# A change to a kernel

A Trainium2 kernel in raw Bass. Each change is traced through the code before it is run; then its result is given, and at the end why.

## The inputs

From the reference program:

~~~python
D_MODEL = 1024
BATCH = 1
SEQ = 256
DEPTH = 1
RET_HEADS = 4
RET_QK_DIM = 128
RET_V_DIM = 256
RET_CHUNK = 128
RET_QK_W = RET_HEADS * RET_QK_DIM
RET_V_W = RET_HEADS * RET_V_DIM
NA_HEADS = 8
NA_HEAD_DIM = 64
NA_W = NA_HEADS * NA_HEAD_DIM
GRID_W = 64
NA_WIN_ROWS = 8
NA_WIN_COLS = 16
NA_Q_BLOCK_COLS = 16
NA_K_BLOCK_COLS = 32
NA_REL_ROWS = 2 * NA_WIN_ROWS - 1
NA_REL_COLS = 2 * NA_WIN_COLS - 1
D_FF = 2816
RMS_EPS = 1e-6
ROPE_BASE = 10000.0
NEG_INF = -1e30
MIX_SPLITS = (RET_QK_W, RET_QK_W, RET_V_W, RET_V_W, NA_W, NA_W, NA_W, D_MODEL, D_MODEL)
MIX_IN_W = sum(MIX_SPLITS)
DEPTH_2 = 2
N_MIXERS = 2
N_MOBA_LAYERS = (DEPTH_2 + 1) // 2
N_DIFF_LAYERS = DEPTH_2 // 2
MOBA_HEAD_DIM = 64
MOBA_HEADS = D_MODEL // MOBA_HEAD_DIM
MOBA_BLOCK = 256
MOBA_TOPK = 3
MOBA_Q_CHUNK = 16
DIFF_HEAD_DIM = 64
DIFF_HEADS = D_MODEL // (2 * DIFF_HEAD_DIM)
DIFF_Q_BLOCK = 128
D_FF_2 = 4 * D_MODEL
ROPE_THETA = 500000.0
MOBA_ROT = MOBA_HEAD_DIM // 4
LN_EPS = 1e-5
def setup_inputs(seed=0):
    out = dict(first_inputs(seed))
    for name, value in second_inputs(seed + 1).items():
        if name != "x":
            out[name + "_2"] = value
    return out
def setup_inputs(seed=0):
    import zlib
    import numpy as np
    out = dict(_drawn_inputs(seed))
    spreads = {}
    factors = {'na_rel_bias': 8.0,
     'ffn2_post_norm': 3.357,
     'diff_lam_q1_2': 5.783,
     'diff_lam_k1_2': 4.168,
     'diff_lam_k2_2': 3.695,
     'diff_subln_g_2': 8.0}
    for name, (base, spread) in spreads.items():
        noise = np.random.default_rng([zlib.crc32(name.encode()), seed]).standard_normal(out[name].shape)
        drawn = base * np.exp(spread * noise) if base else spread * noise
        out[name] = __import__('jax').numpy.asarray(drawn.astype(out[name].dtype))
    for name, factor in factors.items():
        out[name] = (out[name] * factor).astype(out[name].dtype)
    return out
~~~

## The kernel

This version passes the check below. Parts that the changes do not touch are left out, as marked.

~~~python
from contextlib import ExitStack
import math
import numpy as np
import concourse.bass as bass
from concourse import mybir
ALU = mybir.AluOpType
ACT = mybir.ActivationFunctionType
AX = mybir.AxisListType
F32 = mybir.dt.float32
F32R = mybir.dt.float32r
U32 = mybir.dt.uint32
I32 = mybir.dt.int32
P = 128
SEQ = 256
NT = SEQ // P
D = 1024
KD = D // P
BANK = 512
# ... lines 19 to 128 left out
def two_blocks_kernel(nc, d, out):
    with ExitStack() as ctx:
# ... lines 131 to 133 left out
            return ctx.enter_context(nc.semaphore(name))
        def at(name, shape, offset):
            return nc.alloc_sbuf_tensor_at(name, shape, F32R, offset=offset)
        w_base = (nc.sbuf_base + 31) // 32 * 32
        w_raw = sb("w_raw", [P, RING, UNIT])
        lo_w = at("lo_w", [P, RING, UNIT], w_base)
        hi_w = sb("hi_w", [P, RING, UNIT], F32R)
        x = sb("x", [P, NT, D])
        xT_both = sb("xT", [P, KD, 2, SEQ], F32R)
        xT_hi, xT_lo = xT_both[:, :, 0, :], xT_both[:, :, 1, :]
        hT_hi = sb("hT_hi", [P, 4, SEQ], F32R)
        hT_lo = sb("hT_lo", [P, 4, SEQ], F32R)
        aux = sb("aux", [P, 4096])
        piece_acc = sb("piece_acc", [P, 2, BANK])
        piece_sums = sb("piece_sums", [P, 16 * N_PIECE])
        area_base = (nc.sbuf_base + 31) // 32 * 32
        area = sb("area", [P, 13824])
        hT2_hi = at("hT2_hi", [P, 4, SEQ], area_base + 4 * 8192)
        hT2_lo = at("hT2_lo", [P, 4, SEQ], area_base + 4 * 9216)
        ident = sb("ident", [P, P])
        quad = sb("quad", [P, P])
        table_in = sb("table_in", [P, 8])
        ln_eps = sb("ln_eps", [P, 1])
        root = sb("root", [P, NT])
        half_var = sb("half_var", [P, NT])
        vec_cols = sb("vec_cols", [P, 96])
        adab_cols = sb("adab_cols", [P, 96])
        mod_cols = sb("mod_cols", [P, 96])
        c_act = sb("c_act", [P, KD])
        aff_a = sb("aff_a", [P, 4, KD])
        aff_b = sb("aff_b", [P, 4, KD])
        decay = sb("decay", [P, 2 * RET_H])
        dk = sb("dk", [P, 6, 2 * RET_H])
        lam = sb("lam", [P, 4])
        subln = sb("subln", [P, P])
        na_mask = sb("na_mask", [P, GRID])
        sq = sb("sq", [P, NT, 2])
        rstd = sb("rstd", [P, NT])
        sq_x = sb("sq_x", [P, NT])
        rstd_x = sb("rstd_x", [P, NT])
        newton = sb("newton", [P, 4, 4 * NT])
        moments = sb("moments", [P, NT, 2])
        head_sq = sb("head_sq", [P, 4, NT])
        head_rstd = sb("head_rstd", [P, 4 * NT])
        head_eps = sb("head_eps", [P, 4, NT])
        head_root = sb("head_root", [P, 2, 2 * NT])
        shift = sb("shift", [P, NT])
        top = sb("top", [P, 2, 2, NT])
        total = sb("total", [P, 4, 4])
        inv = sb("inv", [P, 4])
        bst = sb("bst", [P, NT, 2, 6])
        last = sb("last", [P, 8])
        rel_dram = nc.dram_tensor("rel_scratch", (REL_USED * NA_H, GRID * P), F32, kind="Internal").ap()
        head_dram = nc.dram_tensor("head_scratch", (10, 32, 32, P), F32, kind="Internal").ap()
        na_dram = nc.dram_tensor("na_scratch", (NA_SENT, 16, 32, P), F32, kind="Internal").ap()
        p_dram = nc.dram_tensor("weights_scratch", (P_SENT, 24, 32, P), F32, kind="Internal").ap()
        mod_dram = nc.dram_tensor("mod_scratch", (96, P), F32, kind="Internal").ap()
        ps = ctx.enter_context(nc.psum_tensor("ps", [P, 8 * BANK], F32))
        def bank(b, n=1):
            return ps[:, b * BANK:(b + n) * BANK]
        def part(off, n, t=None):
            v = area[:, off:off + n]
            return v if t is None else v.rearrange("p (t n) -> p t n", t=t)
        act_s = part(0, NT * MLP_B, NT)
        hid = part(1024, NT * MLP_B, NT)
        zt = part(2048, NT * D, NT)
# ... lines 200 to 206 stand in the diff
        nv = part(6144, 1024, NT)
        y_nat = part(7168, 2048, NT)
        silu_rg = [part(0, 1024, NT), part(1024, 1024, NT)]
        stage = [part(7168, 1024, NT), part(8192, 1024, NT)]
        bias = [part(10240, 512, NT), part(10752, 512, NT)]
        scr = [part(11264 + 512 * i, 512) for i in range(5)]
        ret_probs, decays = scr[0:2], scr[2:4]
        decay_tmp = scr[4]
        na_scores, na_probs = scr[0], scr[1:3]
        na_probsT = [part(2048 + 512 * h, 512) for h in range(4)] + scr[3:5] + [part(9216 + 512 * h, 512) for h in range(2)]
        na_turned_P = [aux[:, 3072 + 512 * i:3584 + 512 * i] for i in range(2)]
        late_queries, late_turned = [part(0, 1024), part(1024, 1024)], [part(8192, 1024), part(3072, 1024)]
        q2T = [v.rearrange("p (t c n) -> p c t n", c=4, t=NT) for v in late_queries]
        moba_k2T = [part(2048, 1024, 4), part(3072, 1024, 4)]
        diff_k2T = [aux[:, 3072:4096].rearrange("p (c n) -> p c n", c=4), moba_k2T[1]]
        v2 = part(4096, 2048, NT)
        stage2 = [part(6144, 1024, NT), part(7168, 1024, NT)]
        o2 = part(8192, 2048, NT)
        probs = [part(10240, 768), part(11008, 768)]
        moba_probsT = part(11776, 768)
        moba_sent = [part(9216, 768), aux[:, 3072:3840], part(8192, 768), part(9216, 768)]
        probs_w, diff_probsT = part(11776, 384), part(12160, 384)
        rope2_t = [part(12544 + 128 * i, 128, NT) for i in range(4)]
        causal = part(13056, 3 * P)
        rot2 = part(13440, 4 * 8 * ROT).rearrange("p (c t n) -> p c t n", c=2, t=NT)
        vec_rows, later_rows, adab_rows = area[0:32, 0:P], area[0:64, 4608:4608 + P], area[0:96, 4608 + P:4608 + 2 * P]
        rel = area[0:REL_USED * NA_H, 11264 - P:11264]
        mod_rows = piece_acc[0:96, 0, 0:P]
        row_a, row_g, row_b = (aux[:, i * D:(i + 1) * D] for i in range(3))
        ffn_hT = [(hT_hi, hT_lo, 0), (hT_hi, hT_lo, 2), (hT2_hi, hT2_lo, 0)]
        mlp_hT = [(hT_hi, hT_lo, 0), (hT2_hi, hT2_lo, 0)]
        turned_hT = [(hT_hi, hT_lo, 0), (hT_hi, hT_lo, 2), (hT2_hi, hT2_lo, 0), (hT2_hi, hT2_lo, 2)]
        turned_lo, turned_sum, turned_sq = part(0, 512, 2), part(512, 512, 2), part(1024, 512, 2)
        relu_t = [aux[:, 1024 + 512 * i:1536 + 512 * i] for i in range(2)]
        rot1 = aux[:, 2048:2304].rearrange("p (c t n) -> p c t n", c=2, t=NT)
        rope1_t = [aux[:, 2304 + 256 * i:2560 + 256 * i] for i in range(4)]
        row_ffn = part(12288, D)
        lam_in, lam_prod = part(4096, 4 * HD, 4), part(4096 + 4 * HD, HD)
        ada_mlp = part(4096, 2 * UNIT)
        squares_of = aux[:, 3584:4096].rearrange("p (t n) -> p t n", t=NT)
        quarter_f32 = [aux[:, 3072:3584], aux[:, 3584:4096]]
        sq_dump = part(0, 4 * BANK, 4)
        head_squares = piece_acc[:, 1, :].rearrange("p (t n) -> p t n", t=NT)
        w_landed = [sem(f"w_landed{i}") for i in range(RING)]
        w_hi, w_lo, w_used = sem("w_hi"), sem("w_lo"), sem("w_used")
        act_done, hid_done = sem("act_done"), sem("hid_done")
        hidT, hidT_hi, hidT_lo = sem("hidT"), sem("hidT_hi"), sem("hidT_lo")
        up_low, up_sum, up_sq = sem("up_low"), sem("up_sum"), sem("up_squared")
        turned_hi_done, turned_lo_done = sem("turned_hi"), sem("turned_lo")
        part_done = sem("part_done")
        sq_done = sem("sq_done")
        shift_done = sem("shift_done")
        x_quarter, z_quarter = sem("x_quarter"), sem("z_quarter")
        xT_done, xT_out, xT_lo_done = sem("xT_done"), sem("xT_out"), sem("xT_lo_done")
        var_done, root_done = sem("var_done"), sem("root_done")
        xT_pair, xT_lo_pair = sem("xT_pair"), sem("xT_lo_pair")
        z_half, xT_half = sem("z_half"), sem("xT_half")
        third_part_taken = sem("third_part_taken")
        xT_hi_pair, xT_hi_done = sem("xT_hi_pair"), sem("xT_hi_done")
        norm_in, norm_root = sem("norm_in"), sem("norm_root")
        chunksT = sem("chunksT")
        ch_act, ch_lo = sem("ch_act"), sem("ch_lo")
        x_new = sem("x_new")
        xsq_done, rstd_x_done = sem("xsq_done"), sem("rstd_x_done")
        proj_out = sem("proj_out")
        rot_done, headT, headT_out = sem("rot_done"), sem("headT"), sem("headT_out")
        head_turned, head_saved, head_landed = sem("head_turned"), sem("head_saved"), sem("head_landed")
# ... lines 274 to 499 left out
        def _(pe):
# ... lines 501 to 835 left out
            def ret_scores(h):
                pe.wait_ge(head_landed, 2 * 16)
# ... lines 838 to 856 left out
            def na_scores_of(pair):
                pe.wait_ge(head_landed, 4 * 16)
# ... lines 859 to 1080 left out
        def _(act):
# ... lines 1082 to 1272 left out
                split_hi(u0 + 31)
                turned_hi(N_TURN - 1)
                split_hi(u0 + 32)
                if u0 == U_MLP1:
                    split_hi(u0 + 33)
                    split_hi(u0 + 34)
            act.dma_start(ident[:, :], d["ident"]).then_inc(ld_ident, 16)
            act.dma_start(vec_rows[0:KD, :], d["ffn1_pre_norm"].rearrange("o (k p) -> (o k) p", p=P)).then_inc(ld_gain, 16)
            act.wait_ge(table_zero, 2)
            act.activation(table_in[:, 1:2], table_in[:, 0:1], ACT.Copy)
            f1 = vec_cols[:, C_F1:C_F1 + KD]
            act.wait_ge(vec_out, 1)
            act.wait_ge(xT_done, 1)
            for c in (2, 3):
                src = ps[:, first_chunk(c):first_chunk(c) + P]
                act.activation(xT_hi[:, c, tile(0)], src, ACT.Copy, scale=f1[:, c:c + 1]).then_inc(first_x_hi, 1)
            act.wait_ge(first_landed, 32)
            for k in range(2):
                cols = slice(k * BANK, (k + 1) * BANK)
                act.activation(hi_w[:, 0, cols], w_raw[:, 0, cols], ACT.Copy).then_inc(first_hi, 1)
            act.wait_ge(w_landed[0], 32)
            for k, done in ((2, first_hi), (3, w_hi)):
                cols = slice(k * BANK, (k + 1) * BANK)
                act.activation(hi_w[:, 0, cols], w_raw[:, 0, cols], ACT.Copy).then_inc(done, 1)
            quarter_out(0, 0, 1, f1)
            quarter_out(0, 1, 1, f1)
            act.wait_ge(w_landed[ring_slot(1)], landed(1))
            for k in range(2):
                cols = slice(k * BANK, (k + 1) * BANK)
                act.activation(hi_w[:, 1, cols], w_raw[:, 1, cols], ACT.Copy).then_inc(first_hi, 1)
            act.activation(hi_w[:, 1, UNIT // 2:UNIT], w_raw[:, 1, UNIT // 2:UNIT], ACT.Copy).then_inc(w_hi, 1)
            split_hi(2)
            for t in range(NT):
                x_squares(-1, t)
            for u in range(3, AHEAD):
                split_hi(u)
            act.wait_ge(vec_out, 2)
            act.activation(c_act[:, :], vec_cols[:, C_C:C_C + KD], ACT.Silu).then_inc(c_done, 1)
            swiglu(U_FFN1, B_FFN1, 1, small_vectors)
            after_rms(S_FFN1, U_MIX, vec_cols[:, C_MIX:C_MIX + KD])
            def mix_out(b):
                name, j = MIX_BLOCKS[b]
                act.wait_ge(w_used, U_MIX + 2 * b + 2)
                if b == 0:
                    act.wait_ge(rstd_x_done, 2)
                if b in (2, 3):
                    act.wait_ge(head_turned, b - 1)
                if name == "rg" and j == 0:
                    act.wait_ge(ret_s, RET_H)
                if name == "gr":
                    act.wait_ge(gated, 2)
                if name == "gn":
                    act.wait_ge(ret_y, RET_H)
                    act.wait_ge(at_o, 4)
                func = {"rg": ACT.Silu, "gr": ACT.Sigmoid, "gn": ACT.Sigmoid}.get(name, ACT.Copy)
                col = slice(j * BANK, (j + 1) * BANK)
                for t in range(NT):
                    dst = {"rq": stage[0][:, t, :], "rk": stage[1][:, t, :], "nq": stage[0][:, t, :],
                           "nk": stage[1][:, t, :], "rv": v_nat[:, t, col], "nv": nv[:, t, :],
                           "rg": silu_rg[j][:, t, :], "gr": g_ret[:, t, col], "gn": g_na[:, t, col]}[name]
                    ins = act.activation(dst, bank(4 + 2 * (b % 2) + t), func, scale=rstd_x[:, t:t + 1])
                ins.then_inc(proj_out, 1)
            u = U_MIX
            for slot in range(2 * N_MIX):
                if slot % 2 == 0 and slot >= 2:
                    mix_out(slot // 2 - 1)
# ... lines 1339 to 1345 stand in the diff
                    act.wait_ge(ret_y, h + 1)
                    act.wait_ge(ret_sq, h)
                    if h >= 2:
                        act.wait_ge(ret_out, h - 1)
                    for t in range(NT):
                        off = (2 + h % 2) * BANK + t * RET_DV
                        ins = act.activation(squares_of[:, t, :], ps[:, off:off + RET_DV], ACT.Square,
                                             accum_out=head_sq[:, h % 2, t:t + 1])
                    ins.then_inc(ret_sq, 1)
                if slot in (5, 6, 10, 11):
                    h = (5, 6, 10, 11).index(slot)
                    act.wait_ge(exponent_done, h + 1)
                    act.activation(decays[h % 2], decays[h % 2], ACT.Exp).then_inc(decay_done, 1)
                if 0 <= slot - 15 < NA_H:
                    h = slot - 15
                    act.wait_ge(at_m, h + 1)
                    if h >= 2:
                        act.wait_ge(na_turned, h - 1)
                    for t in range(NT):
                        ins = act.activation(na_probs[h % 2][:, t * SEQ:(t + 1) * SEQ], na_scores[:, t * SEQ:(t + 1) * SEQ],
                                             ACT.Exp, scale=-1.0, bias=top[:, 0, 0, t:t + 1],
                                             accum_out=total[:, h % 2, t:t + 1])
                    ins.then_inc(at_e, 1)
                for pair in {21: (0,), 23: (1,), 25: (2, 3)}.get(slot, ()):
                    off = NA_BANK[pair] * BANK
                    act.wait_ge(at_o, 2 * pair + 2)
                    act.activation(hT_hi[:, pair, :], ps[:, off:off + SEQ], ACT.Copy).then_inc(ch_act, 1)
                split_hi(u + slot + AHEAD)
            mix_out(N_MIX - 1)
            for j in range(2):
# ... lines 1376 to 1382 stand in the diff
                split_hi(u + slot + AHEAD)
            chunk_his(CH_MERGED, 4, lambda k: 6 * BANK + k * SEQ, hT_hi, 0)
            for slot in range(2 * N_MIX + 5, 2 * N_MIX + 7):
                split_hi(u + slot + AHEAD)
            chunk_his(CH_MERGED + 4, 4, lambda k: k * SEQ, xT_hi, 4)
            split_hi(U_FFN2 + 1)
            after_rms(S_MIX, U_FFN2, vec_cols[:, C_F2:C_F2 + KD])
            swiglu(U_FFN2, B_FFN2, 3)
            after_rms(S_FFN2, U_MOBA, aff_a[:, 0, :], aff_b[:, 0, :])
            def attention(u0, pb, hb, ab, ch_o, diff):
                tb = ab - P_SENT - NA_SENT
                k2T = diff_k2T if diff else moba_k2T
                def project_out(b):
                    name, j = QKV_BLOCKS[b]
                    n = 2 * j + (name == "k")
                    act.wait_ge(w_used, u0 + 2 * b + 2)
                    if n == 2 and name == "q":
                        act.wait_ge(head_turned, 6 + hb // 2 + 1)
                    if n == 3 and name == "k":
                        act.wait_ge(headT, hb // 2 + 1)
                    for t in range(NT):
                        dst = v2[:, t, j * BANK:(j + 1) * BANK] if name == "v" else stage2[n % 2][:, t, :]
                        ins = act.activation(dst, bank(4 + 2 * (b % 2) + t), ACT.Copy)
                    ins.then_inc(proj_out, 1)
                def weights_out(c):
                    act.wait_ge(at_t, tb + c + 1)
                    if not diff and c == P_SENT:
                        act.wait_ge(p_saved, 64 * P_SENT)
                    act.wait_ge(at_o, ab + c)
                    n = 3 * P if diff else 6 * P
                    dst = diff_probsT if diff else moba_probsT
                    act.activation(dst[:, 0:n], ps[:, 2 * BANK:2 * BANK + n], ACT.Copy).then_inc(at_p, 1)
                def exps(c):
                    act.wait_ge(at_m, ab + c + 1)
                    if diff and c >= 4:
                        act.wait_ge(at_w, c - 3)
                    elif not diff and c >= 4:
                        act.wait_ge(at_shares, c - 3)
                    for e in range(2):
                        for t, cols in enumerate([slice(0, P), slice(P, 3 * P)]):
                            pr = probs[c % 2][:, e * 3 * P:(e + 1) * 3 * P][:, cols]
                            ins = act.activation(pr, pr, ACT.Exp, scale=-1.0, bias=top[:, c % 2, e, t:t + 1],
                                                 accum_out=total[:, c % 4, 2 * e + t:2 * e + t + 1])
                    ins.then_inc(at_e, 1)
                def squares(c):
                    act.wait_ge(at_o, ab + c + 1)
                    act.wait_ge(at_sq, c)
                    act.wait_ge(at_out, c)
                    for t in range(NT):
                        off = 3 * BANK + SEQ + t * P
                        ins = act.activation(head_squares[:, t, 0:P], ps[:, off:off + P], ACT.Square,
                                             accum_out=head_sq[:, c % 4, t:t + 1])
                    ins.then_inc(at_sq, 1)
                def modulation_rows(n):
                    act.wait_ge(mod_T, n + 1)
                    rows, off = (32, 3 * BANK + SEQ) if n else (64, 3 * BANK)
                    act.activation(mod_rows[0:rows, :], ps[0:rows, off:off + P], ACT.Copy).then_inc(mod_row, 1)
                def norm_root_of(n):
                    act.wait_ge(norm_in, n + 1)
                    act.activation(head_root[:, n, :], head_sq[:, 2 * n:2 * n + 2, :].rearrange("p c t -> p (c t)"),
                                   ACT.Sqrt, scale=1.0 / P).then_inc(norm_root, 1)
                def pair_his(n):
                    base = PAIR_BANK[n] * BANK
                    chunk_his(ch_o + 2 * n, 2, lambda k: base + k * SEQ, xT_hi, 2 * n)
                def output_hi(c):
                    act.wait_ge(at_o, ab + c + 1)
# ... lines 1449 to 1545 left out
        def _(vec):
# ... lines 1547 to 1830 left out
            def swiglu(u0, b0, first, p0, n_pieces, between=None, sums=None):
# ... lines 1832 to 1847 left out
                for i in range(N_FF - 2):
# ... lines 1849 to 1851 left out
                    if piece is not None and i > 0:
                        piece_half(piece, 0, aux)
                    hidden_lo(b, i, 2, ffn_hT[i % 3])
                    if piece is not None and i == 0:
                        piece_half(piece, 0, aux)
                    if piece is not None:
                        piece_half(piece, 1, aux)
# ... lines 1859 to 2040 left out
            for slot in range(2 * N_MIX):
# ... lines 2042 to 2065 left out
                    if h < NA_SENT:
                        vec.wait_ge(na_shares, h + 1)
                        if h >= 2:
                            vec.wait_ge(na_saved, 64 * (h - 1))
                        vec.transpose(na_turned_P[h % 2].rearrange("p (m t k) -> p m t k", m=NT, t=NT),
                                      na_probs[h % 2].rearrange("p (t m k) -> p m t k", m=NT, t=NT))\
                           .then_inc(na_turned, 1)
                if slot == 4:
                    later_vectors()
                if slot in (2, 4):
                    n = slot // 2 - 1
                    vec.wait_ge(proj_out, PB_MIX + n + 1)
                    if n == 1:
                        vec.wait_ge(rot_done, 1)
                    for t in range(NT):
                        rows = stage[n][:, t, :].rearrange("p (h c n) -> p h c n", h=RET_H, c=2)
                        a, b = rows[:, :, 0, :], rows[:, :, 1, :]
                        cos, sin = (rot1[:, i, t, :].unsqueeze(1).broadcast_to([P, RET_H, 64]) for i in range(2))
                        tm = [rope1_t[i].rearrange("p (h n) -> p h n", h=RET_H) for i in range(4)]
                        vec.tensor_tensor(tm[0], a, cos, ALU.mult)
                        vec.tensor_tensor(tm[1], b, sin, ALU.mult)
                        vec.tensor_tensor(tm[2], a, sin, ALU.mult)
                        then(vec.tensor_tensor(tm[3], b, cos, ALU.mult))
                        vec.tensor_tensor(a, tm[0], tm[1], ALU.subtract)
                        ins = vec.tensor_tensor(b, tm[2], tm[3], ALU.add)
                        if t == 0:
                            then(ins)
                    ins.then_inc(rot_done, 1)
                if slot in (2, 4, 6, 8):
                    n = slot // 2 - 1
                    vec.wait_ge(proj_out, PB_MIX + n + 1)
                    if n < 2:
                        vec.wait_ge(rot_done, n + 1)
                    if n >= 1:
                        vec.wait_ge(head_saved, 64 * n)
                    vec.transpose(turned, stage[n % 2].rearrange("p t n -> p (t n)")).then_inc(head_turned, 1)
                if 0 <= slot - 9 < RET_H:
                    h = slot - 9
                    vec.wait_ge(ret_s, h + 1)
                    vec.wait_ge(decay_done, h + 1)
                    if h >= 2:
                        vec.wait_ge(ret_y, h - 1)
                    vec.scalar_tensor_tensor(out=ret_probs[h % 2], in0=bank(h % 2), scalar=RET_DK ** -0.5,
                                             in1=decays[h % 2], op0=ALU.mult, op1=ALU.mult).then_inc(ret_p, 1)
                if slot in (5, 6, 10, 11):
                    h = (5, 6, 10, 11).index(slot)
                    if h >= 2:
                        vec.wait_ge(ret_p, h - 1)
                    then(vec.tensor_scalar(decay_tmp, relu_t[0], decay[:, h:h + 1], None, ALU.mult))
                    vec.scalar_tensor_tensor(out=decays[h % 2], in0=relu_t[1], scalar=decay[:, RET_H + h:RET_H + h + 1],
                                             in1=decay_tmp, op0=ALU.mult, op1=ALU.add).then_inc(exponent_done, 1)
                if 0 <= slot - 11 < RET_H:
                    h = slot - 11
                    vec.wait_ge(ret_sq, h + 1)
                    rsqrt(head_rstd[:, 0:NT], head_sq[:, h % 2, :], NT, 1.0 / RET_DV, RMS_EPS)
                    for t in range(NT):
                        off = (2 + h % 2) * BANK + t * RET_DV
                        ins = vec.tensor_scalar(y_nat[:, t, h * RET_DV:(h + 1) * RET_DV], ps[:, off:off + RET_DV],
                                                head_rstd[:, t:t + 1], None, ALU.mult)
                    ins.then_inc(ret_out, 1)
                if slot in (16, 18):
                    j = slot // 2 - 8
                    vec.wait_ge(proj_out, PB_MIX + 8 + j)
                    vec.wait_ge(ret_out, RET_H)
                    col = slice(j * BANK, (j + 1) * BANK)
                    vec.tensor_tensor(y_nat[:, :, col], y_nat[:, :, col], silu_rg[j], ALU.mult).then_inc(gated, 1)
# ... lines 2132 to 2139 stand in the diff
                    vec.wait_ge(ch_act, CH_NA + pair + 1)
                    vec.tensor_tensor(hT_lo[:, pair, :], ps[:, off:off + SEQ], hT_hi[:, pair, :].bitcast(F32),
                                      ALU.subtract).then_inc(ch_lo, 1)
                split_lo(U_MIX + slot + AHEAD)
            def both(first):
                return bank(first, 2).rearrange("p (t n) -> p t n", t=NT)
            u = U_MIX + 2 * N_MIX
            cols = [slice(0, BANK), slice(BANK, 2 * BANK)]
# ... lines 2148 to 2154 stand in the diff
            split_lo(u + AHEAD)
            for n in range(2):
                vec.wait_ge(w_used, u + n + 1)
                vec.wait_ge(proj_out, PB_MIX + N_MIX)
                vec.tensor_tensor(g_na[:, :, cols[n]], g_na[:, :, cols[n]], both(6 - 2 * n), ALU.mult)\
                   .then_inc(half_merged, 1)
                split_lo(u + n + 1 + AHEAD)
            split_lo(u + 3 + AHEAD)
            def merge(n):
                vec.wait_ge(w_used, u + 4 + 2 * n)
                vec.wait_ge(half_merged, n + 1)
                then(vec.tensor_tensor(g_ret[:, :, cols[n]], g_ret[:, :, cols[n]], both(2 * n), ALU.mult))
                vec.tensor_tensor(g_ret[:, :, cols[n]], g_ret[:, :, cols[n]], g_na[:, :, cols[n]], ALU.add)\
                   .then_inc(merged, 1)
            merge(0)
            split_lo(u + 4 + AHEAD)
            chunk_los(CH_MERGED, 4, lambda k: 6 * BANK + k * SEQ, hT_hi, hT_lo, 0)
            split_lo(u + 5 + AHEAD)
            merge(1)
            split_lo(u + 6 + AHEAD)
            chunk_los(CH_MERGED + 4, 4, lambda k: k * SEQ, xT_hi, xT_lo, 4)
            split_lo(u + 7 + AHEAD)
            after_rms(S_MIX, U_FFN2, row_a, 1.0)
            swiglu(U_FFN2, B_FFN2, 0, PIECES[0], PIECES[1], sums=first_modulation)
            after_rms(S_FFN2, U_MOBA, row_ffn, 0.5)
            def attention(u0, pb, hb, ab, ch_o, diff):
                tb = ab - P_SENT - NA_SENT
                k2T = diff_k2T if diff else moba_k2T
                def rotate(n):
                    buf = stage2[n % 2]
                    vec.wait_ge(proj_out, pb + 3 * (n // 2) + n % 2 + 1)
                    if n == 0:
                        vec.wait_ge(ld_tab, 16 * 5)
                    vec.wait_ge(rot_done, hb + 2 + n)
                    rows = buf.rearrange("p t (h n) -> p t h n", n=HD)
                    a, b = rows[:, :, :, 0:ROT], rows[:, :, :, ROT:2 * ROT]
                    cos, sin = (rot2[:, i, :, :].rearrange("p t (h n) -> p t h n", n=ROT) for i in range(2))
                    tm = [r.rearrange("p t (h n) -> p t h n", n=ROT) for r in rope2_t]
                    vec.tensor_tensor(tm[0], a, cos, ALU.mult)
                    vec.tensor_tensor(tm[1], b, sin, ALU.mult)
                    vec.tensor_tensor(tm[2], a, sin, ALU.mult)
                    then(vec.tensor_tensor(tm[3], b, cos, ALU.mult))
                    vec.tensor_tensor(a, tm[0], tm[1], ALU.subtract)
                    vec.tensor_tensor(b, tm[2], tm[3], ALU.add).then_inc(rot_done, 1)
                    if n in (0, 2):
                        vec.wait_ge(rot_done, hb + 2 + n + 1)
                        vec.transpose(late_turned[n // 2], buf.rearrange("p t n -> p (t n)")).then_inc(head_turned, 1)
                def heads_out(n):
                    if n in (0, 2):
                        return
                    vec.wait_ge(headT, hb // 2 + n // 2 + 1)
                    vec.tensor_copy(k2T[n // 2], bank(0, 2).rearrange("p (c n) -> p c n", c=4)).then_inc(headT_out, 1)
                def scores(c):
                    vec.wait_ge(at_s, ab + c + 1)
                    if c >= 1:
                        vec.wait_ge(at_e, ab + c - 1)
                    if diff and c >= 2:
                        vec.wait_ge(at_w, c - 1)
                    elif not diff and 2 <= c < P_SENT + 2:
                        vec.wait_ge(p_turned, c - 1)
                    elif not diff and c >= 2:
                        vec.wait_ge(at_t, tb + c - 1)
                    for e in range(2):
                        for t, cols in enumerate([slice(0, P), slice(P, 3 * P)]):
                            ins = vec.tensor_tensor_reduce(
                                out=probs[c % 2][:, e * 3 * P:(e + 1) * 3 * P][:, cols], in0=bank(e)[:, cols],
# ... lines 2221 to 2383 left out
            after_ln(S_MLP1, U_DIFF)
            attention(U_DIFF, PB_DIFF, 4, NA_H + 8, CH_DIFF_O, True)
            after_ln(S_DIFF, U_MLP2)
            mlp(U_MLP2, B_MLP2, T_MLP2, S_DIFF)
            finish()
        @block.gpsimd
        def _(pool):
            def vector(dst, src):
                pool.dma_start(dst, src).then_inc(ld_vec2, 16)
            pool.memset(rel[:, :], 0.0).then_inc(rel_zero, 1)
            pool.wait_ge(first_landed, 32)
            for col, name in ((C_MIX, "mix_pre_norm"), (C_F2, "ffn2_pre_norm"), (C_C, "c_2")):
                pool.dma_start(vec_rows[col:col + KD, :], d[name].rearrange("o (k p) -> (o k) p", p=P)).then_inc(ld_vec, 16)
            def const(dst, src):
                pool.dma_start(dst, src).then_inc(ld_const, 16)
            def row(dst, src):
                pool.dma_start(dst, src.to_broadcast([P, D])).then_inc(ld_row, 16)
            ada = [d["ada_w_2"][layer].rearrange("(k p) n -> p k n", p=P) for layer in range(2)]
            def modulation(p0, n, buf):
                for p in range(p0, p0 + n):
                    layer, i = p // (N_PIECE // 2), p % (N_PIECE // 2)
                    for half in range(2):
                        if p >= 1:
                            pool.wait_ge(mod_step, KD * (p - 1) + 4 * half + 4)
                        dst = buf[:, half * UNIT:(half + 1) * UNIT].rearrange("p (k n) -> p k n", k=4)
                        pool.dma_start(dst, ada[layer][:, 4 * half:4 * half + 4, i * BANK:(i + 1) * BANK])\
                            .then_inc(mod_landed[half], 16)
            pool.wait_ge(w_lo, AHEAD)
            const(decay[:, 0:RET_H], d["ret_decay_fwd"].to_broadcast([P, RET_H]))
            const(decay[:, RET_H:2 * RET_H], d["ret_decay_bwd"].to_broadcast([P, RET_H]))
            for i, name in enumerate(("diff_lam_q1_2", "diff_lam_k1_2", "diff_lam_q2_2", "diff_lam_k2_2")):
                const(lam_in[:, i, :], d[name].to_broadcast([P, HD]))
            const(subln[:, :], d["diff_subln_g_2"].to_broadcast([P, P]))
            const(na_mask[:, :], d["na_mask"])
            const(quad[:, :], d["quad"])
            vector(later_rows[0:32, :], d["ln_g_2"].rearrange("l j (k p) -> (l j k) p", p=P))
            vector(later_rows[32:64, :], d["ln_b_2"].rearrange("l j (k p) -> (l j k) p", p=P))
            vector(adab_rows[:, :], d["ada_b_2"].rearrange("l (k p) -> (l k) p", p=P))
            pool.wait_ge(w_lo, RING + 1)
            modulation(0, 4, aux)
            row(row_ffn, d["ffn1_post_norm"])
            modulation(4, PIECES[0] - 4, aux)
            pool.wait_ge(rel_zero, 1)
            pad = GRID - 1 - REL_C // 2
            for h in range(NA_H):
                pool.dma_start(rel[h * REL_USED:(h + 1) * REL_USED, pad:pad + REL_C],
                               d["na_rel_bias"][0, h, 8 - GRID_R:7 + GRID_R, :]).then_inc(rel_in, 16)
            pool.wait_ge(rel_in, 16 * NA_H)
            pool.dma_start(rel_dram.rearrange("r (q c) -> r q c", c=P),
                           rel.unsqueeze(1).broadcast_to([REL_USED * NA_H, GRID, P])).then_inc(rel_out, 16)
            pool.wait_ge(rel_out, 16)
            def bias_of(h):
                if h >= 2:
                    pool.wait_ge(at_m, h - 1)
                if h >= 1:
                    pool.wait_ge(bias_in, 64 * h)
                for r in range(GRID_R):
                    src = bass.AP(tensor=rel_dram.tensor, offset=(h * REL_USED + GRID_R - 1 - r) * GRID * P + GRID - 1,
                                  ap=[[P - 1, GRID], [GRID * P, GRID_R], [1, GRID]])
                    rows = slice((r % 2) * GRID, (r % 2 + 1) * GRID)
                    dst = bias[h % 2][rows, r // 2, :].rearrange("p (k c) -> p k c", c=GRID)
                    pool.dma_start(dst, src).then_inc(bias_in, 16)
            def heads_saved(n, src):
                pool.wait_ge(head_turned, n + 1)
                for a in range(4):
                    rows = slice(32 * a, 32 * a + 32)
                    pool.dma_start(head_dram[n].rearrange("y i k -> i y k")[:, :, rows],
                                   src[rows, :].rearrange("p (y j) -> p y j", j=32)).then_inc(head_saved, 16)
            def heads_loaded(n, dst):
                pool.wait_ge(head_saved, 64 * (n + 1))
                pool.dma_start(dst.rearrange("p (x n) -> p x n", n=P),
                               head_dram[n].rearrange("(x b) i n -> (b i) x n", b=4)).then_inc(head_landed, 16)
            def heads_exchanged(n, src, dst):
                heads_saved(n, src)
                heads_loaded(n, dst)
            pool.wait_ge(mod_step, KD * PIECES[0])
            row(row_a, d["mix_post_norm"])
            for i in range(2):
                pool.dma_start(relu_t[i], d["relu_t"][i]).then_inc(ld_tab, 16)
            pool.dma_start(rot1.rearrange("p c t n -> p (c t n)"), d["rot1"]).then_inc(ld_tab, 16)
            for h in range(2):
                bias_of(h)
            for n in range(4):
# ... lines 2467 to 2476 stand in the diff
            modulation(PIECES[0], PIECES[1], aux)
            pool.wait_ge(x_quarter, quarter(S_FFN2, 1, 1))
            pool.dma_start(causal, d["causal"]).then_inc(ld_tab, 16)
            pool.dma_start(rot2.rearrange("p c t n -> p (c t n)"), d["rot2"]).then_inc(ld_tab, 16)
            pool.wait_ge(mod_row, 1)
            pool.dma_start(mod_dram[0:64, :], mod_rows[0:64, :]).then_inc(mod_st, 16)
            pool.wait_ge(mod_st, 16)
            for n, s in enumerate((S_MOBA, S_MLP1, S_DIFF, S_MLP2)):
                layer, j = n // 2, n % 2
                r0 = 48 * layer + 24 * j + 16
                row(row_a, mod_dram[r0:r0 + KD, :].rearrange("k p -> (k p)").unsqueeze(0))
                row(row_g, d["ln_g_2"][layer, j:j + 1, :])
                row(row_b, d["ln_b_2"][layer, j:j + 1, :])
                if s == S_MLP2:
                    continue
                if s == S_MOBA:
                    pool.wait_ge(z_quarter, 1)
                    modulation(PIECES[0] + PIECES[1], PIECES[2], ada_mlp)
                pool.wait_ge(x_new, NT * (n + 1))
                if s == S_MLP1:
                    pool.wait_ge(mod_row, 2)
                    pool.dma_start(mod_dram[64:96, :], mod_rows[0:32, :]).then_inc(mod_st, 16)
                    pool.wait_ge(mod_st, 32)
            z = zt[:, 0, half_cols(1)]
            pool.wait_ge(ld_row, 16 * 3 * (S_MLP2 - S_MOBA + 2))
            pool.wait_ge(side_normed, 1)
            pool.tensor_tensor(z, z, row_g[:, half_cols(1)], ALU.mult).then_inc(side_gated, 1)
            pool.wait_ge(side_gated, 1)
            pool.tensor_tensor(x[:, 0, half_cols(1)], z, row_b[:, half_cols(1)], ALU.add).then_inc(side_fin, 1)
def _tables():
    tok = np.arange(SEQ)
    tables = {"ident": np.eye(P, dtype=np.float32), "quad": np.tile(np.eye(32, dtype=np.float32), (4, 4))}
    qc = np.arange(P) % GRID
    start = np.clip(qc - 8, 0, GRID - 16)
    kc = np.arange(GRID)
    inside = (kc[None, :] >= start[:, None]) & (kc[None, :] < start[:, None] + 16)
    tables["na_mask"] = np.where(inside, 0.0, NEG).astype(np.float32)
    tri = np.where(np.arange(P)[None, :] <= np.arange(P)[:, None], 0.0, NEG).astype(np.float32)
    tables["causal"] = np.concatenate([tri, np.zeros_like(tri), tri], axis=1)
    dist = np.stack([tok[None, :] - (np.arange(P)[:, None] + P * m) for m in range(NT)], axis=1).reshape(P, NT * SEQ)
    tables["relu_t"] = np.stack([np.maximum(dist, 0), np.maximum(-dist, 0)]).astype(np.float32)
    def rotary(inv):
        ang = tok.astype(np.float32)[:, None] * inv[None, :]
        cs = np.stack([np.cos(ang), np.sin(ang)]).astype(np.float32)
        return cs.reshape(2, NT, P, -1).transpose(2, 0, 1, 3)
    lin = np.linspace(0.0, 1.0, RET_DK // 2, dtype=np.float32)
    tables["rot1"] = rotary((1.0 / (np.float32(10000.0) ** lin)).astype(np.float32)).reshape(P, -1)
    inv2 = np.float32(500000.0) ** (-np.arange(0, 2 * ROT, 2, dtype=np.float32) / np.float32(2 * ROT))
    r2 = rotary(inv2.astype(np.float32))
    tables["rot2"] = np.tile(r2[:, :, :, None, :], (1, 1, 1, 8, 1)).reshape(P, -1)
    return {k: np.ascontiguousarray(v) for k, v in tables.items()}
def kernel(**inputs):
    import concourse.bacc as bacc
    from concourse.bass_utils import run_bass_kernel_spmd as run
    nc = bacc.Bacc("TRN2", target_bir_lowering=False, num_devices=1)
    arrays, aps = {}, {}
    for name, value in {**inputs, **_tables()}.items():
        a = np.ascontiguousarray(value)
        arrays[f"in_{name}"] = a
        aps[name] = nc.dram_tensor(f"in_{name}", a.shape, mybir.dt.from_np(a.dtype), kind="ExternalInput").ap()
    out = nc.dram_tensor("out_0", (1, SEQ, D), F32, kind="ExternalOutput").ap()
    two_blocks_kernel(nc, aps, out)
    return run(nc, [arrays], core_ids=[0]).results[0]["out_0"]
~~~

## The check

Each version is built for the chip and then run in the instruction-level simulator with its race detector on. The run must end, and the outputs must be finite and agree with the reference within bounds. A version can fail by a data race, a semaphore race, a deadlock, NaN or inf, wrong values, a read of memory that it has not written, or a refusal by the build. The simulator fills memory that was never written with NaN and refuses most reads of bytes that still belong to an earlier tile.

## Change 1, to the kernel above

~~~diff
--- before.py
+++ after.py
@@ -200,7 +200,7 @@
         mix_heads = [part(off, 1024) for off in (0, 1024, 4096, 5120)]
         qT, kT, nqT, nkT = [v.rearrange("p (t c n) -> p c t n", c=4, t=NT) for v in mix_heads]
         turned = part(9216, 1024)
-        y_landed = [aux[:, 1024 + 1024 * j:2048 + 1024 * j] for j in range(2)]
+        y_rows = [aux[:, 1024 + 1024 * j:2048 + 1024 * j] for j in range(2)]
         g_ret = part(0, 2048, NT)
         v_nat = part(2048, 2048, NT)
         g_na = v_nat
@@ -1339,7 +1339,6 @@
                 if NA_SENT <= slot - 17 < NA_H:
                     h = slot - 17
                     act.wait_ge(at_t, h - NA_SENT + 1)
-                    act.wait_ge(head_saved, 64 * 6)
                     act.activation(na_probsT[h], bank(2), ACT.Copy).then_inc(at_p, 1)
                 if 0 <= slot - 11 < RET_H:
                     h = slot - 11
@@ -1376,7 +1375,7 @@
                 act.wait_ge(head_landed, 16 * (4 + j + 1))
                 for t in range(NT):
                     dst = xT_hi[:, 4 * j:4 * j + 4, tile(t)]
-                    src = y_landed[j].rearrange("p (t c n) -> p t c n", c=4, t=NT)[:, t]
+                    src = y_rows[j].rearrange("p (t c n) -> p t c n", c=4, t=NT)[:, t]
                     ins = act.activation(dst, src, ACT.Copy)
                 ins.then_inc(ch_act, 4)
             for slot in range(2 * N_MIX, 2 * N_MIX + 5):
@@ -2132,8 +2131,7 @@
                 if slot in (17, 19):
                     j = slot // 2 - 8
                     vec.wait_ge(gated, j + 1)
-                    vec.wait_ge(head_saved, 64 * (4 + j))
-                    vec.transpose(turned.rearrange("p (t n) -> p t n", t=NT), y_nat[:, :, j * BANK:(j + 1) * BANK])\
+                    vec.transpose(y_rows[j].rearrange("p (t n) -> p t n", t=NT), y_nat[:, :, j * BANK:(j + 1) * BANK])\
                        .then_inc(head_turned, 1)
                 for pair in {21: (0,), 23: (1,), 25: (2, 3)}.get(slot, ()):
                     off = NA_BANK[pair] * BANK
@@ -2148,7 +2146,7 @@
             for j in range(2):
                 vec.wait_ge(ch_act, CH_RET + 4 * j + 4)
                 for t in range(NT):
-                    src = y_landed[j].rearrange("p (t c n) -> p t c n", c=4, t=NT)[:, t]
+                    src = y_rows[j].rearrange("p (t c n) -> p t c n", c=4, t=NT)[:, t]
                     hi, lo = (x_part[:, 4 * j:4 * j + 4, tile(t)] for x_part in (xT_hi, xT_lo))
                     ins = vec.tensor_tensor(lo, src, hi.bitcast(F32), ALU.subtract)
                 ins.then_inc(ch_lo, 4)
@@ -2467,10 +2465,10 @@
                 heads_exchanged(n, turned, mix_heads[n])
             for h in range(2, NA_H):
                 bias_of(h)
-                if h in (4, 6):
-                    heads_saved(2 + h // 2, turned)
-                if h in (5, 7):
-                    heads_loaded(1 + (h + 1) // 2, y_landed[(h - 5) // 2])
+            for j in range(2):
+                heads_saved(4 + j, y_rows[j])
+            for j in range(2):
+                heads_loaded(4 + j, y_rows[j])
             pool.wait_ge(x_quarter, quarter(S_MIX, 1, 1))
             row(row_ffn, d["ffn2_post_norm"])
             pool.wait_ge(xT_lo_done, quarter(S_FFN2, 1, 1))
~~~

### Trace

1. The hunks, in order.
 - Hunk 1 renames `y_landed` to `y_rows`, with the same bytes: `aux[:, 1024:2048]` and `aux[:, 2048:3072]`.
 - Hunk 2 removes `act.wait_ge(head_saved, 64 * 6)` before the copy into `na_probsT[h]`.
 - Hunk 3 renames the source of ScalarE's high split.
 - Hunk 4 makes VectorE's transposes at slots 17 and 19 write `y_rows[j]` instead of `turned`, and removes `vec.wait_ge(head_saved, 64 * (4 + j))`.
 - Hunk 5 renames the source of the low split.
 - Hunk 6 takes the saves and loads of n = 4, 5 out of the bias loop. After it come two saves in a row, from `y_rows[0]` and `y_rows[1]`, then two loads into the same buffers. Semaphores: `head_turned`, `head_saved`, `head_landed`.

2. Names and shapes. The printed uses of `y_landed` in the two splits and the pool code are all renamed. The new destination `y_rows[j].rearrange("p (t n) -> p t n", t=NT)` is [128, 2, 512] F32 in SBUF. That matches the old destination and the source `y_nat[:, :, j * BANK:(j + 1) * BANK]`. All 128 partitions are used and no bytes are added, so operand legality closes.

3. Hunk 4, slot 17: does the transpose overwrite live data in `aux[:, 1024:2048]`? Those bytes are `relu_t[0]` and `relu_t[1]`, read by VectorE at slots 5, 6, 10 and 11. The last read, at slot 11, increments `exponent_done` to 4. ScalarE waits for that and then increments `decay_done`. VectorE waits `decay_done` 4 at slot 12, before slot 17. The write comes after a completion chain; closed.

4. Slot 19: `aux[:, 2048:3072]` holds `rot1` (2048 to 2304) and `rope1_t[0..2]` (2304 to 3072). Their users are VectorE's rotations at slots 2 and 4. Each ends in `rot_done`, and VectorE itself waits `rot_done` n + 1 before turning the stage. `na_turned_P` starts at 3072 and `squares_of` at 3584, so neither overlaps. `row_a` ends at 1024. Closed.

5. The removed VectorE wait. For j = 0 it was `head_saved` 256, protecting `turned` from the save of n = 3. For j = 1 it was 320, protecting the save of n = 4. Neither new transpose writes `turned`, and `y_rows[0]` and `y_rows[1]` are disjoint. `vec.wait_ge(gated, j + 1)` remains and covers the source. Nothing needs the removed wait here.

6. Hunk 2: `na_probsT[6]` and `na_probsT[7]` are `part(9216, 512)` and `part(9728, 512)`, the bytes of `turned`. Can ScalarE overwrite `turned` while the save of n = 3 reads it? `heads_loaded(3, ...)` waits `head_saved` 64 * 4 = 256. Before its scores TensorE waits `pe.wait_ge(head_landed, 4 * 16)`, and `at_t` follows those scores through the softmax. With only four saves issued, 256 needs every increment of saves 0 to 3. The saves of n = 4, 5 no longer read `turned`. The removal closes.

7. Hunk 6, progress. `head_turned` reaches 4 at slots 2, 4, 6 and 8, then 5 at slot 17 and 6 at slot 19. `heads_saved(4, ...)` waits 5 and `heads_saved(5, ...)` waits 6. The preceding `bias_of(7)` waits `at_m` 6 and `bias_in` 448, neither of which needs the moved saves. ScalarE waits `head_landed` 80 and 96 only after the slot loop. No printed cycle of waits appears.

8. Hunk 6, counts. Before the new loops `head_saved` is exactly 256, since load 3 waited for it. The pool queue then executes:
 - wait `head_turned` 5; four DMAs from `y_rows[0]` to `head_dram[4]`, each + 16;
 - wait `head_turned` 6; four DMAs from `y_rows[1]` to `head_dram[5]`, each + 16;
 - only then, inside `heads_loaded(4, y_rows[0])`, `pool.wait_ge(head_saved, 64 * 5)`, that is 320.
 No wait on `head_saved` stands between the two groups of four.

9. Does 320 mean that save 4 is complete? Up to eight DMAs are in flight, worth 128 increments, and the wait needs any 64 of them. For example, three DMAs of n = 4 give 48 and one of n = 5 gives 16; the sum is 320 with one save's piece of `head_dram[4]` outstanding. The Trainium skill's DMA page says that two DMAs of one queue are not ordered in completion, and that when DMAs in flight share a semaphore, a later one's early engine increments can fill an earlier one's count. Pool program order therefore does not close this.

10. Can another line keep save 5 from being issued early? The only gate between the groups is `head_turned` 6. VectorE raises it at slot 19 after `gated` 2, with no wait on save 4 now. The pool queue first passes `bias_of(7)`, which waits `at_m` 6, so both `head_turned` counts are likely present already and the eight starts go back to back. In the old code load 4 waited 320 before save 5 was issued, so that wait had only one meaning. The finding stands: different increments can meet the wait of 320.

11. What follows an early pass? `heads_loaded(4, y_rows[0])` reads `head_dram[4]` while a save may still be writing it. It also writes `aux[:, 1024:2048]` in place while that save may still be reading it. Both are data races, consequences of the ambiguous wait. Load 5 waits 384, the sum of all six saves, and is sound.

12. `head_landed` has a similar shape. Loads 4 and 5 each add 16 from 64, and ScalarE waits 80 for j = 0. Load 5 is issued after `head_saved` 384, with no wait for load 4 to land. Increments of load 5 can therefore fill the 80. Loads 4 and 5 were likewise not separated by a landing wait earlier, only by bias work, so this one is weaker evidence of how the detector judges the pattern. Load 5 cannot be issued before the wait of step 9, so that wait is met first.

13. Later users of `aux`. ScalarE reads `y_rows` after `head_landed`, and VectorE reads after `ch_act`. The next `modulation(PIECES[0], PIECES[1], aux)` follows the pool's waits on `x_quarter` and `xT_lo_done`, as before. Nothing new there.

14. Weighing. The buffer moves and removed waits close. The fault is the shared `head_saved` count: the wait for 320 comes after both groups of saves are issued, so increments of save 5 can stand in for those of save 4. The data races on `head_dram[4]` and `y_rows[0]` follow only through that wait. The forecast is a semaphore race, met first at `heads_loaded(4, y_rows[0])`. The remaining doubt is whether the detector treats the DMAs of one queue as completing in order.

Verdict before the run: it fails with a semaphore race (chance of passing: 27 in 100).

### Result

The version failed with a semaphore race.

~~~text
SemaphoreRace: Pool (I-11014) waits for semaphore $149 head_saved >= 320, which can be met by Pool (I-11004) (incremented it to 272), Pool (I-11005) (incremented it to 288), Pool (I-11006) (incremented it to 304), Pool (I-11007) (incremented it to 320) and also by Pool (I-11009) (incremented it to 336), Pool (I-11010) (incremented it to 352), Pool (I-11011) (incremented it to 368), Pool (I-11012) (incremented it to 384): on hardware the wait may pass after either.
~~~

## Trying a fix

Step 9 found it: I-11004 to I-11007 are the four saves of n = 4, I-11009 to I-11012 those of n = 5, and I-11014 is the 320 wait. Save 5 must follow that wait; for step 12's `head_landed` overlap, load 4 is to land before load 5 is issued.

~~~diff
--- before.py
+++ after.py
@@ -2467,7 +2467,6 @@
                 bias_of(h)
             for j in range(2):
-                heads_saved(4 + j, y_rows[j])
-            for j in range(2):
-                heads_loaded(4 + j, y_rows[j])
+                pool.wait_ge(head_landed, 16 * (4 + j))
+                heads_exchanged(4 + j, y_rows[j], y_rows[j])
             pool.wait_ge(x_quarter, quarter(S_MIX, 1, 1))
             row(row_ffn, d["ffn2_post_norm"])
~~~

Save 5 is now issued after the wait for 320, and load 5 after load 4 has landed at 80, so neither count can be filled by the other transfer. Each in-place load follows its completed save. The new waits ask only for DMAs already issued, and `head_turned` 6 needs neither transfer, so no cycle appears. What remains is a hazard in left-out lines, or one behind the removed ScalarE wait that the first message hid. Chance of passing: 85 in 100.

The patched version passed the check.

The run confirms that the patched version passes; it was not run on a chip. The patch cures the fault: wait 320 now precedes save 5. It gives up the overlap of the two saves and of load 4 with save 5 and load 5. `pool.wait_ge(head_landed, 16 * (4 + j))` adds order whose need no run tested: without it, the exchange order alone already closes the reported wait. The kernel before the change passed with no such wait, with save 5 and the wait for 384 between loads 4 and 5, and the exchange order alone restores that. The sentence that save 5 must follow the wait for 320 is also too strict: a wait for 384 before load 4 would count every increment of both saves.

## Why change 1 failed

The deciding rule is in the message, and the Trainium skill's DMA page agrees: DMAs of one queue are not ordered in completion, and DMAs in flight that share a semaphore can fill each other's count.

The earlier passing kernel has the same wait for 320, but there `heads_loaded` for n = 4 ran at h = 5, before `heads_saved` for n = 5 at h = 6. The increments of save 5 were therefore ordered after the wait.

The failing version's result can be wrong on a chip too: load 4 may read `head_dram[4]` and overwrite `y_rows[0]` while a save of n = 4 is unfinished.

The trace in hindsight. Steps 8 to 10 decided it, and the message ended the doubt whether one queue's DMAs count as ordered. One detail of step 12 is false: in the earlier kernel loads 4 and 5 were separated not "only by bias work" but also by save 5 and the wait for 384, though by no landing wait.

Step 9's example is coarse: by the same DMA page each engine's increment lands after that engine's earlier writes, so the count would fill early through some engines running ahead of others rather than through one whole DMA overtaking another. Step 6 leans on left-out scores and softmax lines for `at_t`.

Step 12's second suspicion, ScalarE's `head_landed` wait of 80, is not settled by these runs. The failing run stopped earlier, and in the patched version the pool queue waits for 80 before it issues save 5 and load 5, so load 5 cannot help to meet that count.

To carry over. When a change batches DMA groups that share one semaphore, check every wait for an intermediate count: if a later group's increments are ordered neither after the wait nor after the increments that it counts, wait for the total of all groups issued, or separate them.
